# A change to a kernel

A Trainium2 kernel in Tile. Each change is traced through the code before it is run; then its result is given, and at the end why.

## The inputs

From the reference program:

~~~python
D_MODEL = 1024
BATCH = 1
SEQ = 512
DEPTH = 1
GRID_W = 64
CTX_LEN = 256
D_A = D_MODEL
HEAD_A = 64
H_A = D_A // HEAD_A
R_W = 64
R_A = 64
R_G = 128
SHIFT_W = 3
GN_EPS = 64e-5
D_B = D_MODEL
CHUNK = 128
G_B = 8
C_B = D_B // G_B
N_EXP = 16
CAP_FACTOR = 2
D_FF = 2 * D_MODEL
N_RWKV = 3 * D_A + 2 * R_W + 2 * R_A + R_G
N_IN = N_RWKV + 2 * D_B + 2 * D_MODEL
ALPHA = (2 * DEPTH) ** 0.25
BETA = (8 * DEPTH) ** -0.25
LN_EPS = 1e-5
_first_inputs = first_inputs
_narrow_inputs = first_inputs
DEPTH_2 = 2
N_EVEN = (DEPTH_2 + 1) // 2
N_ODD = DEPTH_2 // 2
EPS = 1e-6
DA_HEADS = 4
DA_HEAD_DIM = 64
DA_WIDTH = DA_HEADS * 2 * DA_HEAD_DIM
Q_BLOCK = 128
T5_BUCKETS = 32
T5_MAX_DIST = 128
LRU_WIDTH = D_MODEL // 2
LRU_BLOCKS = 8
LRU_BLOCK = LRU_WIDTH // LRU_BLOCKS
CONV_W = 4
CONV_PAD = (2, 1)
LRU_C = 8.0
EVEN_IN = 4 * DA_WIDTH + 2 * LRU_WIDTH
EVEN_MIX = DA_WIDTH + LRU_WIDTH
NA_HEADS = 16
NA_HEAD_DIM = 64
NA_WIDTH = NA_HEADS * NA_HEAD_DIM
NA_WIN_R = 8
NA_WIN_C = 16
def setup_inputs(seed=0):
    out = dict(first_inputs(seed))
    for name, value in second_inputs(seed + 1).items():
        if name != "x":
            out[name + "_2"] = value
    return out
def setup_inputs(seed=0):
    import zlib
    import numpy as np
    out = dict(_drawn_inputs(seed))
    spreads = {}
    factors = {'ada_b_2': 6.959,
     'norm_g_2': 8.0,
     'final_g_2': 8.519,
     't5_table_2': 8.0,
     'da_lam_2': 8.0,
     'da_subln_g_2': 8.0,
     'lru_conv_b_2': 8.0,
     'lru_w_a_2': 3.358,
     'lru_b_a_2': 47.69,
     'lru_b_x_2': 8.0,
     'na_rpb_2': 8.0}
    for name, (base, spread) in spreads.items():
        noise = np.random.default_rng([zlib.crc32(name.encode()), seed]).standard_normal(out[name].shape)
        drawn = base * np.exp(spread * noise) if base else spread * noise
        out[name] = __import__('jax').numpy.asarray(drawn.astype(out[name].dtype))
    for name, factor in factors.items():
        out[name] = (out[name] * factor).astype(out[name].dtype)
    return out
~~~

## The kernel

This version passes the check below. Parts that the changes do not touch are left out, as marked.

~~~python
import math
from collections import deque
from contextlib import ExitStack
import numpy as np
import concourse.bacc as _bacc
import concourse.bass as bass
import concourse.tile as _tile
from concourse import mybir
from concourse.bass_utils import run_bass_kernel_spmd as _run
F32 = mybir.dt.float32
F32R = mybir.dt.float32r
F16 = mybir.dt.float16
# ... lines 13 to 21 left out
ALPHA = 2.0 ** 0.25
# ... lines 23 to 27 left out
def _consts():
    f = np.float32
    out = {}
    ident = np.eye(128, dtype=f)
# ... lines 32 to 96 left out
    for n, nm in enumerate(("lru_w_a_2", "lru_w_x_2")):
# ... lines 98 to 119 left out
    kk = np.arange(256)
# ... lines 121 to 128 left out
    A = dict(_consts())
# ... lines 130 to 168 left out
def ap_of(view, free):
    return bass.AP(view.tensor, view.offset, [list(view.ap[0])] + [list(f) for f in free])
class K:
    def __init__(self, tc, A, dbg=None):
        self.tc = tc
        self.nc = tc.nc
        self.A = A
# ... lines 176 to 180 left out
    def pool(self, ctx, name, bufs=1, space=None, side=None):
        if side is not None:
            return ctx.enter_context(self.tc.tile_pool(name=name, bufs=bufs, side=side))
        if space is None:
            return ctx.enter_context(self.tc.tile_pool(name=name, bufs=bufs))
        return ctx.enter_context(self.tc.tile_pool(name=name, bufs=bufs, space=space))
    def mm(self, out, lhsT, rhs, start=True, stop=True):
        self.queue(self.nc.tensor.matmul(out, lhsT, rhs, start=start, stop=stop))
        n = math.prod(rhs.shape[1:])
        self.work += max(n * (4 if rhs.dtype == F32 else 1) * lhsT.shape[0] / 128, 48) + 24
    def tp(self, out, in_):
        self.queue(self.nc.tensor.transpose(out, in_, self.cb["ident"]))
        self.work += 280
    def queue(self, ins):
        if self.in_order:
            if self.last is not None:
# ... lines 197 to 217 left out
                nc.vector.scalar_tensor_tensor(t, t, -0.5, x, ALU.mult, ALU.mult)
            nc.vector.scalar_tensor_tensor(out if it == 2 else y, t, 1.5, y, ALU.add, ALU.mult)
    def ln_stats(self, pool, xs, n, eps, tag):
        nc = self.nc
        mv = pool.tile([128, n, 2], F32, name=tag + "mv", tag=tag + "mv")
# ... lines 223 to 229 stand in the diff
        rs = pool.tile([128, n], F32, name=tag + "rs", tag=tag + "rs")
        self.rsqrt(pool, rs, ve, n, tag)
        return mv, rs
    def setup(self, ctx):
        nc, A = self.nc, self.A
        self.per = per = self.pool(ctx, "per")
        cb = per.tile([128, 391], F32, name="cb")
        nc.sync.dma_start(cb, A["c_base"])
        self.cb = {k: cb[:, a:b] for k, (a, b) in CB.items()}
        self.sc = per.tile([128, 8, 32], F32, name="sc")
        with self.tc.tile_pool(name="cvp", bufs=1) as cp:
# ... lines 241 to 243 left out
            nc.scalar.activation(th, cv, AF.Tanh, scale=0.5)
# ... lines 245 to 250 left out
    def rowcast(self, pst, tag, dst, src, idx):
        nc = self.nc
        for h in range(2):
            p = pst.tile([128, 4, 128], F32, "rowc", tag)
            for c in range(4):
                self.mm(p[:, c, :], src[idx(4 * h + c)].to_broadcast([128, 128]), self.cb["ident"])
            nc.scalar.copy(dst[:, 512 * h:512 * h + 512], p.rearrange("p a b -> p (a b)"))
    def layer_norm(self, pool, X, g, b, tag):
        nc = self.nc
        mv, rs = self.ln_stats(pool, [X[:, i, :] for i in range(4)], 4, 1e-5, tag)
        for i in range(4):
            v = X[:, i, :]
            nc.vector.tensor_scalar(v, v, mv[:, i, 0:1], rs[:, i:i + 1], ALU.subtract, ALU.mult)
# ... lines 264 to 289 stand in the diff
    def mods(self, pool, ps, src, blocks, dst, boff, ptag):
        nc = self.nc
        for b in blocks:
            w = pool.tile([128, 8, 512], F32, name="adaw", tag="adaw")
            nc.sync.dma_start(w, src[:, 512 * b:512 * (b + 1)].rearrange("(k p) f -> p k f", p=128))
# ... lines 295 to 301 left out
            for i in range(4):
                self.mm(q[:, i, :], s[:, 128 * i:128 * (i + 1)], self.cb["msel"])
            bb = self.adab[:, boff + 4 * b:boff + 4 * b + 4].unsqueeze(2).to_broadcast([128, 4, 4])
            nc.vector.tensor_tensor(dst[:, 4 * b:4 * b + 4, :], q, bb, ALU.add)
    def mods1(self, pool, ps, src, b, S, ptag):
        nc = self.nc
        p = ps.tile([128, 128], F32, "adap1", ptag)
        cols = src[:, 128 * b:128 * (b + 1)].rearrange("(k p) f -> p k f", p=128)
        for h in range(2):
            w = pool.tile([128, 4, 128], F32, name="adaw1", tag="wst")
# ... lines 312 to 314 left out
        nc.scalar.copy(S, p)
    def mods4(self, ps, S, dst, off, ptag):
        q = ps.tile([128, 4, 4], F32, "adaq4", ptag)
        for i in range(4):
            self.mm(q[:, i, :], S[:, i, :], self.cb["msel"])
        self.nc.vector.tensor_tensor(dst, q, self.adab[:, off:off + 4].unsqueeze(2).to_broadcast([128, 4, 4]), ALU.add)
def body(tc, A, out, dbg=None, upto="all"):
    with ExitStack() as ctx:
# ... lines 323 to 325 left out
        if got is None or upto in ("sgu", "rwkv"):
            return
        xp = k.pool(ctx, "x1p")
        X1 = xp.tile([128, 4, 1024], F32, name="X1")
        H = [xp.tile([128, 8, 512], F32R, name=f"hh{i}") for i in range(2)]
        pst = ps2(k.pool(ctx, "ps2", 1, PSUM), dict(c=4, b=2, g=2))
        st = t2(k, ctx, pst, X1, H, *got, upto)
        if st is not None:
            t3(k, pst, X1, H, out, st, upto)
# ... lines 335 to 338 left out
        p, kk, c = i
        return self.tiles[kk // 4][p, kk % 4, c]
def drain(gen):
    while True:
        try:
            next(gen)
        except StopIteration as e:
            return e.value
def t1(k, ctx, upto):
    nc, A, tc = k.nc, k.A, k.tc
    with ExitStack() as c1:
# ... lines 350 to 353 left out
        pst = ps2(k.pool(c1, "ps1", 1, PSUM))
        HX = [hp.tile([128, 8, 512], F32R, name=f"hx{i}") for i in range(2)]
        wp = k.pool(c1, "wp", 3)
        sp = k.pool(c1, "small", 1)
# ... lines 358 to 366 left out
        def wload(src, n=128, pool=None):
            pool = pool or wp
            H, L = [], []
            for a in (0, 4):
                wl = pool.tile([128, 4, n], F32R, name="wl", tag="wl")
                wh = pool.tile([128, 4, n], F32R, name="wh", tag="wh")
                w = pool.tile([128, 4, n], F32, name="wst", tag="wst")
                nc.sync.dma_start(w, src[:, a:a + 4])
                nc.scalar.copy(wh, w)
                nc.gpsimd.tensor_tensor(wl, w, wh.bitcast(F32), ALU.subtract)
                H.append(wh)
                L.append(wl)
            return Cut(H), Cut(L)
        def gemm3(p, L, R, ls, rs):
            seq = ((0, 0), (0, 1), (1, 0))
            for kk in range(8):
                for n, (a, b) in enumerate(seq):
                    k.mm(p, L[a][ls(kk)], R[b][rs(kk)], kk == 0 and n == 0, kk == 7 and n == 2)
        sl = lambda kk: (slice(None), kk, slice(None))
        def zsteps(ci, c=True, W=None):
            W = W or wload(A["wz"][ci])
# ... lines 388 to 418 left out
        px, pc = zchunk(0)
# ... lines 420 to 423 left out
        px, pc = zchunk(1)
# ... lines 425 to 428 left out
        nc.scalar.activation(SG, SG, AF.Tanh, scale=0.5)
# ... lines 430 to 435 left out
        with k.tc.tile_pool(name="cst", bufs=2) as cst:
            for j in range(8):
                for q in range(2):
                    W = wload(A["wz"][3 + 3 * j + q])
# ... lines 440 to 450 left out
def t1_h(k, pst, HX, HC):
    nc, A = k.nc, k.A
    with ExitStack() as c2:
        ap = k.pool(c2, "adap", 2)
        xp = k.pool(c2, "xp", 1)
        sp = k.pool(c2, "sp", 2)
# ... lines 457 to 463 left out
        for (src, n, H, ci) in ((ct, 2, HC, 1), (xt, 4, HX, 0)):
            mv, rs = k.ln_stats(sp, [src[:, i, :] for i in range(n)], n, 1e-5, f"l{n}")
# ... lines 466 to 479 left out
def t1_sgu(k, pst, zchunk, wload, HX, YS):
    nc, A = k.nc, k.A
    with ExitStack() as c2:
        up = k.pool(c2, "up")
        wvp = k.pool(c2, "wvp", 3)
        sp = k.pool(c2, "usp", 2)
        U = up.tile([128, 8, 512], F32, name="U")
        V = up.tile([128, 4, 1024], F32, name="V")
        rows = up.tile([128, 2, 1024], F32, name="srows")
# ... lines 489 to 493 left out
        for q in range(4):
            W = wload(A["wzv"][q], 256, wvp)
# ... lines 496 to 502 left out
        mv, rs = k.ln_stats(sp, [V[:, i, :] for i in range(4)], 4, 1e-5, "ls")
# ... lines 504 to 519 left out
def t1_rwkv(k, ctx, ch, pst, wp, zsteps, wload, shift, L, YS, YA, GD, PC, upto):
    nc, A = k.nc, k.A
    cb = k.cb
    CH = ExitStack()
    with CH as c2:
# ... lines 525 to 530 left out
        with k.tc.tile_pool(name="mlt", bufs=1) as mp:
# ... lines 532 to 541 left out
        sp = k.pool(c2, "rs", 2)
# ... lines 543 to 558 left out
        SL = [slice(0, 4), slice(4, 8)]
# ... lines 560 to 567 left out
        def weights(j, t):
            js = slice(128 * j, 128 * j + 128)
            for nm, shp, src in (("wa2", [128, 2, 128], A["wa2"][:, :, js]), ("g2", [128, 128], A["g2"][:, js])):
                t[nm] = tp.tile(shp, F32, name=nm, tag=nm, bufs=2)
# ... lines 572 to 579 left out
        def load_k2(j, t):
            pss = pst.tile([128, 6, 2], F32, "ss", "g")
            for i in range(6):
                k.mm(pss[:, i, :], t["sq"][:, 128 * i:128 * i + 128], cb["hsel"])
            ss = sp.tile([128, 12], F32, name="ss", tag="ss")
            nc.vector.tensor_scalar(ss, pss.rearrange("p a b -> p (a b)"), 1e-12, None, ALU.max)
            t["rs"] = rs = sp.tile([128, 12], F32, name="rskk", tag="rskk")
            k.rsqrt(sp, rs, ss, 12, "rk")
            yield 0
        def load_k3(j, t):
            kt, rs = t["k"], t["rs"]
            t["kk"] = kk = tp.tile([128, 768], F32, name="kk", tag="kk", bufs=2)
# ... lines 592 to 622 left out
        def prep(j, t, part, free):
# ... lines 624 to 645 left out
            for s in range(2):
                nc.scalar.activation(sig[:, s, :], pw[s][:, 0, :], AF.Tanh, scale=0.5,
                                     bias=L["a0h"][:, 2 + dirs[s], j:j + 1])
            th = gp.tile([128, 2, 256], F32, name="th", tag="th")
            for s in range(2):
                nc.scalar.activation(th[:, s, :], pw[s][:, 1, :], AF.Tanh, scale=0.5,
                                     bias=L["a0h"][:, dirs[s], j:j + 1])
# ... lines 653 to 660 left out
            E = EP[env["ng"] % 3]
# ... lines 662 to 670 left out
            for h, (a, b) in enumerate(HALF):
# ... lines 672 to 674 left out
                nc.vector.scalar_tensor_tensor(bq, sv(th[a:b]), 1.0, winh(t["kk"], (a, b)), ALU.add, ALU.mult)
                eng.tensor_tensor(kq, sv(kd[a:b]), winh(t["k"], (a, b)), ALU.mult)
                if x:
                    sf = dirs.index(0)
                    ws = slice(256 * sf, 256 * sf + 256)
# ... lines 680 to 684 left out
            def late():
                W = g["W"] = gp.tile([128, 8, 2, 128], F32, name="W", tag="W", bufs=3)
# ... lines 687 to 694 left out
                    eng.tensor_tensor(wv[:, :, :, 0:64], winh(t["kk"], (a, b)), eview(0, 2), ALU.mult)
# ... lines 696 to 698 left out
                LS = g["LS"] = gp.tile([128, 2, 8, 64], F32, name="LS", tag="LS", bufs=3)
# ... lines 700 to 707 left out
                AM = g["AM"] = gp.tile([128, 8, 128], F32, name="AM", tag="AM", bufs=3)
# ... lines 709 to 739 left out
                    t["Y"] = gp.tile([128, 8, 64], F32, name="Y", tag="Y", bufs=2)
# ... lines 741 to 748 left out
        def invert(g, s):
# ... lines 750 to 752 left out
            TT = g["TT"]
# ... lines 754 to 762 left out
            for lv in range(1, 6):
# ... lines 764 to 766 left out
                P = gp.tile([128, 4, 64], F16, name="P", tag=f"P{s}")
# ... lines 768 to 770 left out
                X = gp.tile([128, 2, 4, 64], F16, name="XX", tag=f"XX{s}", bufs=2)
# ... lines 772 to 798 left out
        def chain(j, t, g, part):
            R = t["RX"] if part else t["RC"]
            E, W, AM, LS, TT = g["E"], g["W"], g["AM"], g["LS"], g["TT"]
            for i in range(4):
# ... lines 803 to 820 left out
                if not last:
                    SD = sp.tile([128, 2, 64], F32, name="SD", tag="SD", bufs=1)
                    for s in range(2):
                        col = 1 if dirs[s] else 64
                        for h, (a, b) in enumerate(HALF):
                            nc.scalar.activation(SD[a:b, s, :], R[a:b, us[s], h, :], AF.Copy,
                                                 scale=E[a:b, us[s], col:col + 1])
# ... lines 828 to 848 left out
                    p = pst.tile([128, 2, 64], F32, "ss", "c")
# ... lines 850 to 876 left out
        def finish1(j, t):
            Y = t["Y"]
# ... lines 879 to 887 left out
            rs = sp.tile([128, 8], F32, name="grs", tag="grs")
# ... lines 889 to 891 left out
        def finish2(j, t):
            Y = t["Y"]
# ... lines 894 to 922 left out
                f = wp.tile([128, 4, 128], F32, name="wst", tag="wst").rearrange("p a b -> p (a b)")
# ... lines 924 to 927 left out
        def branch(wn, R, n, cs, g, acc):
            for c in cs:
                W = wload(A[wn][c])
# ... lines 931 to 933 left out
                    f = wp.tile([128, 4, 128], F32, name="wst", tag="wst").rearrange("p a b -> p (a b)")
# ... lines 935 to 946 left out
        def rows(ctx_, nm, n):
            return [ctx_.enter_context(k.tc.tile_pool(name=nm + str(i), bufs=1, side="right"))
                    .tile([128, n, 512], F32R, name=f"{nm}r{i}") for i in range(2)]
        def branch_b(j, t):
            ch.close()
            with ExitStack() as cs:
                R = rows(cs, "wb", 8)
# ... lines 954 to 967 left out
        def mod1(b):
            while pend:
                k.mods4(pst, *pend.pop(), "g")
            if b % 4 == 0:
                env["S"] = tp.tile([128, 4, 128], F32, name="adas4", tag="adas4")
            c = b - 32
            src, n = (A["ada1"], 16 + b) if b < 32 else (A["ada2"][c // 24], c % 24)
# ... lines 975 to 1105 left out
def t2(k, ctx, pst, X1, MG, R7, PC, upto):
    nc, A, tc = k.nc, k.A, k.tc
    cb = k.cb
    R7, c7 = R7
    with ExitStack() as c1:
# ... lines 1111 to 1116 left out
            w = ring[-1].tile([128, 4096], F32, name="ew", tag="ew")
# ... lines 1118 to 1123 left out
        XN = [m.rearrange("p c (i t) -> p i c t", i=4) for m in MG]
        r = {}
        with ExitStack() as c2:
            merge(k, c2, pst, rp, X1, MG, XN, R7, PC, r)
# ... lines 1128 to 1132 left out
        mp = c1.enter_context(tc.tile_pool(name="moe", bufs=1, side="right"))
        sp = c1.enter_context(tc.tile_pool(name="msp2", bufs=2, side="right"))
        XE, SL = {}, {}
        gt = mp.tile([128, 1024], F32, name="gt2")
        GC = mp.tile([128, 16], F32, name="GC")
        aff = mp.tile([128, 4, 16], F32, name="affk")
# ... lines 1139 to 1141 left out
        def slots(q):
            SL[q] = mp.tile([128, 4, 256], F32R, name="SL", tag="SL", bufs=2)
# ... lines 1144 to 1148 left out
        def gather(q):
            XE[q] = mp.tile([128, 8, 256], F32, name="XE", tag="XE", bufs=2)
            for c in range(8):
# ... lines 1152 to 1155 left out
                nc.scalar.activation(XE[q][:, c, :], p, AF.Identity, scale=sc2[:, c:c + 1],
                                     bias=k.mod[:, 24 + c, 0:1])
        def scatter_rows(g):
            S = []
            SF = SL[g // 2].bitcast(F32)
            o = 128 * (g % 2)
            for n in range(2):
                p = pst.tile([128, 512], F32, "sa", "b")
                for i in range(4):
                    ts = slice(128 * i, 128 * i + 128)
                    if n == 0:
                        nc.tensor.transpose(p[:, ts], SF[:, i, o:o + 128], cb["ident"])
                        continue
                    for h in range(2):
                        k.mm(p[64 - 64 * h:128 - 64 * h, ts],
                             SF[:, i, o + 64 * h:o + 64 * h + 64], cb["ident"])
                S.append(sp.tile([128, 512], F32R, name="S", tag=f"S{n}", bufs=1))
                (nc.scalar.copy, nc.vector.tensor_copy)[n](S[n], p)
# ... lines 1174 to 1178 left out
                        k.mm(pg[64 * h:64 * h + 64, n, 0:1], SF[:, i, o + 64 * n:o + 64 * n + 64], aff[:, i, e:e + 1],
                             i == 0, i == 3)
            nc.vector.tensor_copy(GC[:, 2 * g:2 * g + 2], pg[:, :, 0])
            return S
        slots(0)
# ... lines 1184 to 1199 stand in the diff
            for q in range(2):
                ph = []
                for wn in ("e1", "e3"):
                    p = pst.tile([128, 512], F32, "ph", "c")
                    for b in range(2):
                        fs = slice(1024 * q + 512 * b, 1024 * q + 512 * b + 512)
                        w = wtile(A[wn][e][:, fs], 8)
                        for kk in range(8):
                            k.mm(p[64 * b:64 * b + 64, :], XE[e // 4][:, kk, es], w[:, kk, :], kk == 0, kk == 7)
                    ph.append(p)
                hid = sp.tile([128, 512], F32, name="hid", tag="hid", bufs=1)
                nc.scalar.activation(hid, ph[0], AF.Silu)
                nc.vector.tensor_tensor(hid, hid, ph[1], ALU.mult)
                pt = pst.tile([128, 4, 128], F32, "pt", "b")
                for c in range(4):
                    nc.tensor.transpose(pt[:, c, :], hid[:, 128 * c:128 * c + 128], cb["ident"])
# ... lines 1216 to 1220 left out
                if q == 0 and e % 2 == 0:
                    S = scatter_rows(e // 2)
            if e == 11:
                cr.close()
                t3_consts(k, sp.tile([128, 512], F32, name="t3c", tag="hid", bufs=1))
            if e == 12:
                rows = mp.tile([128, 8, 256], F32, name="l2rows", tag="XE", bufs=2)
                rows = rows.rearrange("p (a b) n -> p a (b n)", a=2)
                nc.sync.dma_start(rows, A["rows"][4:6].unsqueeze(0).to_broadcast([128, 2, 1024]))
            py = pst.tile([128, 512], F32, "py", "b")
# ... lines 1231 to 1238 left out
            if lo == 0:
                Y = [[sp.tile([128, 512], F32R, name=f"Y{a}{b}", tag=f"Y{a}{b}", bufs=1) for b in range(2)]
                     for a in range(2)]
            yf = sp.tile([128, 512], F32, name="yf", tag="yf", bufs=1)
            for h in range(2):
                o = 64 * (h ^ lo)
                r_ = slice(o, o + 64)
                nc.vector.scalar_tensor_tensor(yf[r_, :], py[r_, :], GC[r_, e:e + 1], gt[r_, 512 * h:512 * h + 512],
                                               ALU.mult, ALU.mult)
                nc.scalar.copy(Y[0][h][r_, :], yf[r_, :])
# ... lines 1249 to 1284 stand in the diff
    cb = k.cb
    rw = rp.tile([128, 8, 16], F32, name="rw")
    cr = rp.tile([128, 320], F32, name="cr")
    nc.sync.dma_start(rw, A["rw"])
    nc.sync.dma_start(cr, A["c_route"])
# ... lines 1290 to 1293 left out
    wp = c2.enter_context(tc.tile_pool(name="wop", bufs=2, side="right"))
    W7 = [wp.tile([128, 8, 128], F32R, name=f"w7{i}", bufs=1) for i in range(2)]
    WO = [[wp.tile([128, 8, 512], F32R, name=f"wo{h}{i}", bufs=1) for i in range(2)] for h in range(2)]
    def wsplit(n, dst, src):
        f = wp.tile([128, 512], F32, name="wof", tag="wof", bufs=3)
        f = f.rearrange("p (c n) -> p c n", n=dst[0].shape[-1]) if len(dst[0].shape) > 2 else f
        nc.sync.dma_start(f, src)
        nc.scalar.copy(dst[0], f)
        (nc.vector, nc.gpsimd)[n % 2].tensor_tensor(dst[1], f, dst[0].bitcast(F32), ALU.subtract)
# ... lines 1303 to 1306 left out
    for a in (0, 4):
        wsplit(a // 4, [w[:, a:a + 4] for w in W7], A["wa"][a:a + 4, :, 7, :].rearrange("c p n -> p c n"))
    parts = [part(c) for c in range(4)]
    def wo_half(h):
        for kk in range(8):
            wsplit(kk, [w[:, kk, :] for w in WO[h]], A["wo"][128 * kk:128 * kk + 128, 512 * h:512 * h + 512])
    wo_half(0)
    nc.sync.dma_start(X1, A["x"].rearrange("(n p) d -> p n d", p=128))
    rows = wp.tile([128, 2, 1024], F32, name="l1rows", bufs=1)
    nc.sync.dma_start(rows, A["rows"][2:4].unsqueeze(0).to_broadcast([128, 2, 1024]))
    gt = wp.tile([128, 1024], F32, name="gt1", bufs=1)
    k.rowcast(pst, "c", gt, k.mod, lambda c: (slice(None), 16 + c, slice(0, 1)))
    wo_half(1)
    pb = pst.tile([128, 16], F32, "rb", "b")
    for kk in range(8):
# ... lines 1322 to 1325 left out
    for c in range(8):
# ... lines 1327 to 1333 left out
        nc.scalar.activation(MG[0][:, c, :], th, AF.Copy, scale=0.5)
        nc.vector.scalar_tensor_tensor(MG[1][:, c, :], th, 0.5, MG[0][:, c, :].bitcast(F32), ALU.mult, ALU.subtract)
    def logits(i, xf):
        pl = pst.tile([128, 16], F32, "rl", "g")
        hT = wp.tile([128, 8, 128], F32, name="hT", tag="hT")
        for a in (0, 4):
            p = pst.tile([128, 4, 128], F32, "h2t", "b")
            for kk in range(4):
                nc.tensor.transpose(p[:, kk, :], xf[:, 128 * (a + kk):128 * (a + kk) + 128], cb["ident"])
            nc.scalar.copy(hT[:, a:a + 4, :], p)
        for kk in range(8):
# ... lines 1345 to 1347 left out
    for i in range(4):
        ts = slice(128 * i, 128 * i + 128)
        for h in range(2):
            hs = slice(512 * h, 512 * h + 512)
# ... lines 1352 to 1369 left out
def affinity(k, pst, rp, r):
    nc = k.nc
    cb = k.cb
# ... lines 1373 to 1385 left out
        nc.tensor.transpose(pt[:, 128 * i:128 * i + 128], aff[:, i, :], cb["ident"])
# ... lines 1387 to 1394 left out
    for i in range(4):
        nc.tensor.transpose(pm[:, i, :], wk[:, 128 * i:128 * i + 128], cb["ident"][0:16, 0:16])
# ... lines 1397 to 1405 left out
def split2(k, hi, lo, src, scale=None):
    nc = k.nc
    if scale is None:
        nc.scalar.copy(hi, src)
        nc.vector.tensor_tensor(lo, src, hi.bitcast(F32), ALU.subtract)
    else:
        nc.scalar.activation(hi, src, AF.Copy, scale=scale)
        nc.vector.scalar_tensor_tensor(lo, src, scale, hi.bitcast(F32), ALU.mult, ALU.subtract)
def t3_consts(k, tmp):
    nc, A = k.nc, k.A
# ... lines 1416 to 1437 left out
def rstd(k, pool, ss, tag):
    nc = k.nc
    s = pool.tile([128, 1], F32, name="n3s", tag=tag + "s")
    nc.vector.tensor_reduce(s, ss, AX.X, ALU.add)
    nc.vector.tensor_scalar(s, s, 1.0 / 1024, 1e-6, ALU.mult, ALU.add)
    rs = pool.tile([128, 1], F32, name="n3r", tag=tag + "r")
    k.rsqrt(pool, rs, s, 1, tag + "q")
    return rs
def norm_diag(k, pool, ss, n=2):
    dg = pool.tile([128, 128], F32, name="dg", tag="dg", bufs=n)
    k.nc.vector.tensor_scalar(dg, k.cb["ident"], rstd(k, pool, ss, "n3"), None, ALU.mult)
    return dg
def norm_tile(k, pst, hpool, htag, l, X, H, i, dg):
# ... lines 1451 to 1457 stand in the diff
            kk = a + q
            nc.scalar.activation(hf[:, kk, :], p[:, q, :], AF.Identity, scale=k.S1[:, l, kk:kk + 1],
                                 bias=k.mod2[:, l, kk, 2:3])
    hi, lo = (h[:, :, 128 * i:128 * i + 128] for h in H)
    for a, eng in ((0, nc.vector), (4, nc.gpsimd)):
        nc.scalar.copy(hi[:, a:a + 4], hf[:, a:a + 4])
        eng.tensor_tensor(lo[:, a:a + 4], hf[:, a:a + 4], hi[:, a:a + 4].bitcast(F32), ALU.subtract)
class T3:
    def __init__(self, k, ctx, pst):
        self.k, self.pst = k, pst
        self.xs = k.pool(ctx, "dram3", 1, DRAM).tile([512, 1024], F32, name="xsd")
        self.sm = k.pool(ctx, "sm3")
        self.w3 = k.pool(ctx, "w3", 4)
        self.ce = ExitStack()
# ... lines 1472 to 1495 stand in the diff
            self.gemm3(p, W, H, slice(128 * c, 128 * c + 128), slice(None))
            yield c, p
    def row(self, W, H, i):
        p = self.pst.tile([128, 256], F32, "gr", "g")
        self.gemm3(p, H, W, slice(128 * i, 128 * i + 128), slice(None))
# ... lines 1501 to 1506 stand in the diff
        gt = pool.tile([128, 1024], F32, name="gt3", tag="gt3")
# ... lines 1508 to 1522 stand in the diff
        MX = even(k, st, c2, pst, X, H)
        for i in range(4):
            nc.sync.dma_start(X[:, i, :], st.xs.rearrange("(r c) d -> c r d", c=64)[16 * i:16 * i + 16])
        V = k.pool(c2, "oV").tile([128, 4, 1024], F32, name="oV")
        with ExitStack() as c3:
            pp = k.pool(c3, "eproj", 1)
            ss = st.sm.tile([128, 4, 4], F32, name="ss1")
            norm = lambda i: upto != "even" and norm_tile(k, pst, pp, "hf3", 1, X, H, i, st.dg[i])
            W = []
            for h, i in st.project(MX, A["eow"], 0, pp, X, ss):
                if h < 3:
                    continue
                if i == 0:
                    W.append(st.wload(A["ow"][0]))
                st.dg[i] = norm_diag(k, pp, ss[:, i, :], 4)
# ... lines 1538 to 1542 left out
            st.rows(V, W[0], H, 0, 0)
            norm(2)
            st.rows(V, W[0], H, 1, 0)
            norm(3)
            W.append(st.wload(A["ow"][1]))
            for i in range(4):
                if i > 1:
                    st.rows(V, W[0], H, i, 0)
                st.rows(V, W[1], H, i, 1)
        odd(k, st, pst, X, H, MX, V, out)
def even(k, st, c2, pst, X, H):
    nc, A = k.nc, k.A
    cb = k.cb
    ew = iter(range(2, 12))
    wnext = lambda: st.wload(A["ew"][next(ew)])
# ... lines 1558 to 1563 left out
    with st.ce as c3:
        ap, V = st.ap, st.V
# ... lines 1566 to 1574 left out
        for q in range(2):
            for c_, p in chunks(wnext(), H):
                c = 2 * q + c_
                x = lp.tile([128, 512], F32, name="xc", tag="xc", bufs=2)
                nc.scalar.activation(x, p, AF.Identity, scale=cw(2, c), bias=cbias(c))
# ... lines 1580 to 1583 left out
                for d in range(2):
                    for (g, dst, b) in ((0, sa, ba), (1, sx, bx)):
                        z = pst.tile([128, 512], F32, "elg", "b")
                        k.mm(z, wg[:, 8 * g + 4 * d + c, :], x)
                        nc.scalar.activation(dst[:, d, c, :], z, AF.Sigmoid, bias=b(d, c))
# ... lines 1589 to 1591 left out
        def qk(q):
            for c, p in chunks(wnext(), H):
                nc.scalar.activation(Q[:, 2 * q + c, :], p, AF.Copy, scale=0.125)
# ... lines 1595 to 1598 left out
        def gate(dst, q):
            for c, p in chunks(wnext(), H):
                th = dst[:, 2 * q + c, :]
                nc.scalar.activation(th, p, AF.Tanh, scale=0.5)
                nc.vector.scalar_tensor_tensor(th, th, 1.0, p, ALU.add, ALU.mult)
                yield
        def rest():
            yield from qk(1)
# ... lines 1607 to 1612 stand in the diff
            for q in range(2):
                lru(k, lp, sa, sx, d, q)
        MX = []
        by_row = lambda v: v.rearrange("p (r c) -> p r c", r=8)
        place = lambda n: [m[:, n, :].rearrange("p (c r) -> p r c", r=8) for m in MX]
        def mx():
# ... lines 1619 to 1621 left out
            rp = c2.enter_context(k.tc.tile_pool(name="mxr", bufs=1, side="right"))
            MX.extend(rp.tile([128, 8, 512], F32R, name=f"mx{i}") for i in range(2))
        def recurrent(c):
            o = sa[:, 0, c, :]
            nc.vector.tensor_tensor(o, o, GB[:, c, :], ALU.mult)
            split2(k, *place(4 + c), by_row(o), 0.5)
        TB, PT, lgs, late = {}, {}, {}, []
        def logits(h, b):
# ... lines 1630 to 1633 left out
            P = []
            for m in range(2):
                r = slice(64 * m, 64 * m + 64)
# ... lines 1637 to 1642 left out
                nc.scalar.activation(lg, lg, AF.Exp, scale=-1.0, bias=mx_, accum_out=s[:, m:m + 1])
                P.append(lg)
# ... lines 1645 to 1649 left out
        def turn(h, b):
# ... lines 1651 to 1653 left out
            P = lgs.pop((h, b))
            for c in range(4):
                nc.tensor.transpose(p[:, c, :], P[:, 128 * c:128 * c + 128], cb["ident"])
            nc.scalar.copy(PT[h][:, :, 128 * b:128 * b + 128], p)
        def values(h):
            p = pst.tile([128, 512], F32, "av", "c")
            for c in range(4):
                k.mm(p, V[:, c, 128 * h:128 * h + 128], PT[h][:, c, :], c == 0, c == 3)
# ... lines 1662 to 1664 left out
            nc.scalar.activation(sq, p, AF.Square)
            q = pst.tile([128, 4], F32, "oss", "b")
            for c in range(4):
                k.mm(q[:, c:c + 1], sq[:, 128 * c:128 * c + 128], cb["one1"])
            ms = bp.tile([128, 4], F32, name="oms", tag="oms")
            nc.vector.tensor_scalar(ms, q, 1.0 / 128, 1e-6, ALU.mult, ALU.add)
            rs = bp.tile([128, 4], F32, name="ors", tag="ors")
            k.rsqrt(bp, rs, ms, 4, "orq")
            return O, rs
        def output(h, O, rs):
            q = pst.tile([128, 512], F32, "orb", "b")
            for c in range(4):
                k.mm(q[:, 128 * c:128 * c + 128], rs[:, c:c + 1].to_broadcast([128, 128]), cb["ident"])
            nc.vector.scalar_tensor_tensor(O, O, k.subh, q, ALU.mult, ALU.mult)
            nc.vector.tensor_tensor(O, O, GA[:, h, :], ALU.mult)
            split2(k, *place(h), by_row(O))
        items = [(h, b) for h in range(4) for b in range(4)]
        out = []
# ... lines 1683 to 1689 stand in the diff
            turn(h, b)
            if b == 1 and out:
                output(*out.pop())
            if b == 3:
# ... lines 1694 to 1701 stand in the diff
def softplus_neg(k, tmp, out, lam):
    nc = k.nc
    n = lam.shape[-1]
    ab, u, d, s, s2, acc = (tmp[:, n * i:n * i + n] for i in range(6))
    nc.scalar.activation(ab, lam, AF.Abs)
    nc.scalar.activation(u, ab, AF.Exp, scale=-1.0)
# ... lines 1708 to 1718 left out
def lru(k, lp, sa, sx, d, q):
# ... lines 1720 to 1722 left out
    r, s, t = (lp.tile([128, 2, 512], F32, name=n, tag=n) for n in ("lr", "ls", "lt"))
    for c in range(2):
        n = 4 * d + 2 * q + c
        nc.scalar.activation(v[:, c, :], v[:, c, :], AF.Tanh, scale=k.sp4[:, n:n + 1])
    nc.vector.tensor_scalar(r, v, 1e-36, None, ALU.max)
    nc.scalar.activation(r, r, AF.Ln)
    nc.scalar.activation(s, v, AF.Ln, bias=1.0)
    nc.scalar.activation(r, r, AF.Exp, scale=-0.5)
    nc.scalar.activation(s, s, AF.Exp, scale=-1.0)
# ... lines 1732 to 1740 left out
    for c in range(2):
        o = slice(None, None, -1) if d else slice(None)
        nc.vector.tensor_tensor_scan(g[:, c, o], v[:, c, o], g[:, c, o], 0.0, ALU.mult, ALU.add)
def odd(k, st, pst, X, H, MX, V, out):
    nc, A = k.nc, k.A
    with ExitStack() as c3:
        ap = k.pool(c3, "oat", 2)
        bp = k.pool(c3, "oat2", 2)
        for q in range(2, 4):
            W = st.wload(A["ow"][q])
            for i in range(4):
                st.rows(V, W, H, i, q)
        for q in range(4):
            Q, KK, G = (ap.tile([128, 2, 512], F32, name=n, tag=n) for n in ("oQ", "oK", "oG"))
            for c, p in st.chunks(st.wload(A["ow"][4 + 3 * q]), H):
                nc.scalar.activation(Q[:, c, :], p, AF.Copy, scale=0.125)
            for c, p in st.chunks(st.wload(A["ow"][5 + 3 * q]), H):
                nc.scalar.copy(KK[:, c, :], p)
            for c, p in st.chunks(st.wload(A["ow"][6 + 3 * q]), H):
                nc.scalar.activation(G[:, c, :], p, AF.Tanh, scale=0.5)
# ... lines 1761 to 1766 stand in the diff
        nc.sync.dma_start(fg, A["fin"].unsqueeze(0).to_broadcast([128, 1024]))
        ss = st.sm.tile([128, 4, 4], F32, name="ss2")
        for h, i in st.project(MX, A["oow"], 1, pp, X, ss):
            if h == 3:
                rs = rstd(k, pp, ss[:, i, :], "n2")
                nc.vector.scalar_tensor_tensor(X[:, i, :], X[:, i, :], rs, fg, ALU.mult, ALU.mult)
                nc.sync.dma_start(out.rearrange("(r c) d -> c r d", c=64)[16 * i:16 * i + 16], X[:, i, :])
def neighbours(k, pst, bp, Q, KK, V, G, MX, c):
    nc, A = k.nc, k.A
    av = pst.tile([128, 512], F32, "oav", "b")
    P1, P2 = [], []
    for h in range(2):
        P1.append(pst.tile([128, 2, 256], F32, "ol1", "c"))
        P2.append(pst.tile([128, 384], F32, "ol2", "c"))
    for n, (q0, q1, k0, k1) in enumerate(((64, 192, 0, 256), (192, 320, 128, 384), (320, 448, 256, 512),
                                          (0, 64, 0, 128), (448, 512, 384, 512))):
        for h in range(2):
            r = slice(64 * h, 64 * h + 64)
            o = (P1[h][:, 0, :], P1[h][:, 1, :], P2[h][:, 0:256], P2[h][0:64, 256:384], P2[h][64:128, 256:384])[n]
            k.mm(o, Q[r, q0:q1], KK[r, k0:k1])
    for h in range(2):
        hd = 2 * c + h
        r = slice(64 * h, 64 * h + 64)
        hs = slice(64 * hd, 64 * hd + 64)
# ... lines 1791 to 1793 left out
        L = bp.tile([128, 896], F32, name="oL", tag="oL")
# ... lines 1795 to 1798 left out
        for n, (src, o, w, bo) in enumerate(seg):
            nc.vector.tensor_tensor_reduce(L[:, o:o + w], src, bt[:, bo:bo + w], -1.0, 3e38,
                                           ALU.add, ALU.min, mx[:, n:n + 1])
            nc.scalar.activation(L[:, o:o + w], L[:, o:o + w], AF.Exp, scale=-1.0, bias=mx[:, n:n + 1],
                                 accum_out=s4[:, n:n + 1])
        nc.vector.reciprocal(s4, s4)
        for n, (src, o, w, bo) in enumerate(seg):
            nc.vector.tensor_scalar(L[:, o:o + w], L[:, o:o + w], s4[:, n:n + 1], None, ALU.mult)
        PT = bp.tile([128, 7, 128], F32, name="oPT", tag="oPT")
        for (a, n) in ((0, 4), (4, 3)):
            p = pst.tile([128, 4, 128], F32, "otr", "c")
            for i in range(n):
                nc.tensor.transpose(p[:, i, :], L[:, 128 * (a + i):128 * (a + i) + 128], k.cb["ident"])
# ... lines 1812 to 1815 left out
        for n in range(3):
            o = av[r, 64 + 128 * n:192 + 128 * n]
            k.mm(o, V[:, n, hs], PT[:, 2 * n, :], True, False)
            k.mm(o, V[:, n + 1, hs], PT[:, 2 * n + 1, :], False, True)
        k.mm(av[r, 0:64], V[:, 0, hs], PT[:, 6, 0:64])
        k.mm(av[r, 448:512], V[:, 3, hs], PT[:, 6, 64:128])
    o = bp.tile([128, 512], F32, name="oo", tag="oth")
    nc.vector.tensor_tensor(o, av, G, ALU.mult)
    split2(k, MX[0][:, c, :], MX[1][:, c, :], o, 0.5)
class ps2:
    BUFS = dict(g=2, e=2, b=2, c=1, y=1)
    def __init__(self, pool, bufs=None):
        self.pool = pool
        self.bufs = bufs or self.BUFS
    def tile(self, shape, dt, name, tag):
        return self.pool.tile(shape, dt, name=name, tag=tag, bufs=self.bufs[tag])
# ... lines 1832 to 1842 left out
~~~

## The check

Each version is built for the chip and then run in the instruction-level simulator with its race detector on. The run must end, and the outputs must be finite and agree with the reference within bounds. A version can fail by a data race, a semaphore race, a deadlock, NaN or inf, wrong values, a read of memory that it has not written, or a refusal by the build. The simulator fills memory that was never written with NaN and refuses most reads of bytes that still belong to an earlier tile. Tile gives a tile its slot at its first write; tiles of one tag take their slots in the order in which the code first writes them, while other ready work may be reordered; a deadlock over slots is found when the kernel is built. The race detector takes semaphore waits and drains, with what follows from them, as order. Queue order serves between TensorE's matmuls and transposes, except in the row-tile case below; on another engine it does not order a compute instruction's write after an earlier compute instruction's read, whatever the distance. It also counts as data races, when nothing orders them, two engines on one PSUM bank and 32-partition quadrant, reads included; two matmuls from different row tiles of one tiling mode into one bank and quadrant; and two Pool instructions in which different Q7 cores both read or both write the same 16 partitions, the cores being counted from each operand's start partition. A wait on an engine's compute instruction covers its earlier compute instructions. Most reads of SBUF or PSUM bytes last written under another tensor's name are refused, padding included.

## Change 1, to the kernel above

~~~diff
--- before.py
+++ after.py
@@ -223,7 +223,7 @@
         for i, x in enumerate(xs):
             st = pool.tile([128, 2, 6], F32, name=tag + "st", tag=tag + "st")
             for h in range(2):
-                nc.vector.bn_stats(st[:, h, :], x[:, 512 * h:512 * (h + 1)])
+                nc.vector.bn_stats(st[:, h, :], x[h] if isinstance(x, list) else x[:, 512 * h:512 * (h + 1)])
             nc.vector.bn_aggr(mv[:, i, :], st)
         ve = pool.tile([128, n], F32, name=tag + "ve", tag=tag + "ve")
         nc.vector.tensor_scalar(ve, mv[:, :, 1], eps, None, ALU.add)
@@ -264,26 +264,21 @@
             if g is not None:
                 nc.vector.tensor_tensor(v, v, g, ALU.mult)
                 nc.gpsimd.tensor_tensor(v, v, b, ALU.add)
-    def ln_scale(self, pool, v, tag):
-        mv, rs = self.ln_stats(pool, [v], 1, 1e-5, tag)
+    def ln_scale(self, pool, halves, tag):
+        mv, rs = self.ln_stats(pool, [halves], 1, 1e-5, tag)
         nm = pool.tile([128, 1], F32, name=tag + "nm", tag=tag + "nm")
         self.nc.vector.scalar_tensor_tensor(nm, mv[:, 0, 0:1], -1.0, rs, ALU.mult, ALU.mult)
         return rs, nm
-    def ln_apply(self, out, v, rs, nm, act=False):
-        nc = self.nc
-        for h in range(2):
-            hs = slice(512 * h, 512 * h + 512)
-            if h == 0 or act:
-                nc.scalar.activation(out[:, hs], v[:, hs], AF.Identity, scale=rs, bias=nm)
-            else:
-                nc.vector.tensor_scalar(out[:, hs], v[:, hs], rs, nm, ALU.mult, ALU.add)
     def affine(self, v, g, b):
         for h, eng in enumerate((self.nc.gpsimd, self.nc.vector)):
             hs = slice(512 * h, 512 * h + 512)
             eng.tensor_tensor(v[:, hs], v[:, hs], g[:, hs], ALU.mult)
             eng.tensor_tensor(v[:, hs], v[:, hs], b[:, hs], ALU.add)
     def ln_norm(self, pool, out, v, tag):
-        self.ln_apply(out, v, *self.ln_scale(pool, v, tag))
+        nc = self.nc
+        rs, nm = self.ln_scale(pool, [v[:, 0:512], v[:, 512:1024]], tag)
+        nc.scalar.activation(out[:, 0:512], v[:, 0:512], AF.Identity, scale=rs, bias=nm)
+        nc.vector.tensor_scalar(out[:, 512:1024], v[:, 512:1024], rs, nm, ALU.mult, ALU.add)
     def ln_tile(self, pool, v, g, b, tag):
         self.ln_norm(pool, v, v, tag)
         self.affine(v, g, b)
@@ -1184,16 +1179,13 @@
         gather(0)
         k.rowcast(pst, "c", gt, k.mod, lambda c: (slice(None), 40 + c, slice(0, 1)))
         S = Y = rows = None
-        def add(i, first):
-            for h in range(2):
-                p = pst.tile([128, 512], F32, "pc", "g")
-                for n in range(2):
-                    k.mm(p, S[h][:, 128 * i:128 * i + 128], Y[n][h], n == 0, n == 1)
-                a = X1[:, i, 512 * h:512 * h + 512]
-                if first:
-                    nc.vector.scalar_tensor_tensor(a, a, ALPHA, p, ALU.mult, ALU.add)
-                else:
-                    nc.vector.tensor_tensor(a, a, p, ALU.add)
+        def scatter(i, h, tag, x=None):
+            p = pst.tile([128, 512], F32, "pc", tag)
+            for n in range(2):
+                k.mm(p, S[h][:, 128 * i:128 * i + 128], Y[n][h], n == 0, n == 1 and x is None)
+            if x is not None:
+                k.mm(p, cb["ident"], x, False, True)
+            return p
         for e in range(16):
             es = slice(64 * (e % 4), 64 * (e % 4) + 64)
             HT = sp.tile([128, 16, 64], F32, name="HT", tag="HT")
@@ -1249,36 +1241,51 @@
                 nc.gpsimd.tensor_tensor(Y[1][h][r_, :], yf[r_, :], Y[0][h][r_, :].bitcast(F32), ALU.subtract)
             if lo == 0:
                 continue
-            for i in range(4 if e < 15 else 0):
-                add(i, e == 1)
+            if e == 15:
+                break
+            for i in range(4):
+                for h in range(2):
+                    p = scatter(i, h, "g")
+                    a = X1[:, i, 512 * h:512 * h + 512]
+                    if e == 1:
+                        nc.vector.scalar_tensor_tensor(a, a, ALPHA, p, ALU.mult, ALU.add)
+                    else:
+                        nc.vector.tensor_tensor(a, a, p, ALU.add)
         cw.close()
         st = T3(k, ctx, pst)
-        W = [st.wload(A["ew"][q]) for q in range(2)]
+        ws = st.wfetch(A["ew"][0])
+        W = []
+        sums = {}
+        j = mp.tile([128, 8, 256], F32, name="sqj", tag="XE", bufs=2).rearrange("p a b -> p (a b)")
         def stage(n, i):
             x = X1[:, i, :]
             if n == 0:
-                add(i, False)
-                st.ln[i] = k.ln_scale(sp, x, "l2")
+                sums[i] = [scatter(i, h, "c", x[:, 512 * h:512 * h + 512]) for h in range(2)]
+                st.ln[i] = k.ln_scale(sp, sums[i], "l2")
             elif n == 1:
-                k.ln_apply(x, x, *st.ln[i], True)
+                for h in range(2):
+                    nc.scalar.activation(x[:, 512 * h:512 * h + 512], sums[i][h], AF.Identity, scale=st.ln[i][0],
+                                         bias=st.ln[i][1])
                 k.affine(x, rows[:, 0, :], rows[:, 1, :])
                 k.dump(f"x2_{i}", x)
                 nc.sync.dma_start(st.xs[128 * i:128 * i + 128, :], x)
             elif n == 2:
-                ss = sp.tile([128, 2], F32, name="ss0", tag="ss0")
-                for h in range(2):
-                    j = sp.tile([128, 512], F32, name="sqj", tag="hid", bufs=1)
-                    nc.scalar.activation(j, x[:, 512 * h:512 * h + 512], AF.Square, accum_out=ss[:, h:h + 1])
+                ss = sp.tile([128, 1], F32, name="ss0", tag="ss0")
+                nc.scalar.activation(j[:, 0:1024], x, AF.Square, accum_out=ss)
                 st.dg[i] = norm_diag(k, sp, ss)
             elif n == 3:
                 norm_tile(k, pst, mp, "SL", 0, X1, MG, i, st.dg[i])
             elif upto != "t2":
-                st.rows(st.V, W[0], MG, i, 0)
-                st.rows(st.V, W[1], MG, i, 1)
+                for q in range(2):
+                    st.rows(st.V, W[q], MG, i, q)
         for s in range(8):
             for n in range(4, -1, -1):
                 if 0 <= s - n < 4:
                     stage(n, s - n)
+            if s == 1:
+                W.append(st.wsplit(ws))
+            if s == 2:
+                W.append(st.wload(A["ew"][1]))
     return None if upto == "t2" else st
 def merge(k, c2, pst, rp, X1, MG, XN, R7, PC, r):
     nc, A, tc = k.nc, k.A, k.tc
@@ -1451,7 +1458,7 @@
     nc = k.nc
     hf = hpool.tile([128, 4, 256], F32, name="hf3", tag=htag, bufs=2).rearrange("p a (b t) -> p (a b) t", t=128)
     for a in (0, 4):
-        p = pst.tile([128, 4, 128], F32, "h3", "c")
+        p = pst.tile([128, 4, 128], F32, "h3", "b")
         for q in range(4):
             k.mm(p[:, q, :], X[:, i, 128 * (a + q):128 * (a + q) + 128], dg)
         for q in range(4):
@@ -1472,24 +1479,31 @@
         ctx.enter_context(self.ce)
         self.ap = k.pool(self.ce, "eat")
         self.V = self.ap.tile([128, 4, 512], F32, name="V")
-        self.ln, self.dg = {}, {}
-    def wload(self, src):
+        self.ln, self.dg, self.begun = {}, {}, []
+    def wfetch(self, src):
+        ws = []
+        for a in (0, 4):
+            ws.append(self.w3.tile([128, 4, 256], F32, name="wst", tag="wst", bufs=2))
+            self.k.nc.sync.dma_start(ws[-1], src[:, a:a + 4])
+        return ws
+    def wsplit(self, ws):
         nc = self.k.nc
         Hs, Ls = [], []
-        for a in (0, 4):
+        for w in ws:
             wl = self.w3.tile([128, 4, 256], F32R, name="wl", tag="wl")
             wh = self.w3.tile([128, 4, 256], F32R, name="wh", tag="wh")
-            w = self.w3.tile([128, 4, 256], F32, name="wst", tag="wst", bufs=2)
-            nc.sync.dma_start(w, src[:, a:a + 4])
             nc.scalar.copy(wh, w)
             nc.gpsimd.tensor_tensor(wl, w, wh.bitcast(F32), ALU.subtract)
             Hs.append(wh)
             Ls.append(wl)
         return Cut(Hs), Cut(Ls)
-    def gemm3(self, p, Lh, R, ls, rs):
-        for kk in range(8):
+    def wload(self, src):
+        return self.wsplit(self.wfetch(src))
+    def gemm3(self, p, Lh, R, ls, rs, kks=range(8), start=True, stop=True):
+        for kk in kks:
             for n, (a, b) in enumerate(((0, 0), (0, 1), (1, 0))):
-                self.k.mm(p, Lh[a][:, kk, ls], R[b][:, kk, rs], kk == 0 and n == 0, kk == 7 and n == 2)
+                self.k.mm(p, Lh[a][:, kk, ls], R[b][:, kk, rs], start and kk == kks[0] and n == 0,
+                          stop and kk == kks[-1] and n == 2)
     def chunks(self, W, H):
         for c in range(2):
             p = self.pst.tile([128, 512], F32, "gm", "g")
@@ -1501,6 +1515,12 @@
         return p
     def rows(self, V, W, H, i, q):
         self.k.nc.scalar.copy(V[:, i, 256 * q:256 * q + 256], self.row(W, H, i))
+    def begin(self, tag):
+        i = len(self.begun)
+        p = self.pst.tile([128, 256], F32, "gr", tag)
+        W, MX, kks = self.first
+        self.gemm3(p, MX, W, slice(128 * i, 128 * i + 128), slice(None), kks, stop=False)
+        self.begun.append(p)
     def project(self, MX, src, l, pool, dst, ss):
         k = self.k
         nc = k.nc
@@ -1508,15 +1528,21 @@
         k.rowcast(self.pst, "b", gt, k.mod2[:, l], lambda c: (slice(None), 16 + c, slice(2, 3)))
         for h in range(4):
             hs = slice(256 * h, 256 * h + 256)
-            W = self.wload(src[h])
+            W = self.wload(src[h]) if h else self.first[0]
             for i in range(4):
-                p = self.row(W, MX, i)
+                if h or i >= len(self.begun):
+                    p = self.row(W, MX, i)
+                else:
+                    p = self.begun[i]
+                    kks = [q for q in range(8) if q not in self.first[2]]
+                    self.gemm3(p, MX, W, slice(128 * i, 128 * i + 128), slice(None), kks, start=False)
                 t = pool.tile([128, 256], F32, name="prt", tag="prt", bufs=2)
                 nc.vector.tensor_tensor(t, p, gt[:, hs], ALU.mult)
                 nc.vector.tensor_tensor(dst[:, i, hs], dst[:, i, hs], t, ALU.add)
                 j = pool.tile([128, 256], F32, name="prj", tag="prj", bufs=2)
                 nc.scalar.activation(j, dst[:, i, hs], AF.Square, accum_out=ss[:, i, h:h + 1])
                 yield h, i
+        self.begun = []
 def t3(k, pst, X, H, out, st, upto):
     nc, A, tc = k.nc, k.A, k.tc
     with ExitStack() as c2:
@@ -1607,6 +1633,9 @@
             for q in range(2):
                 yield from gate(GB, q)
                 yield from gate(GA, q)
+            st.first = st.wload(A["eow"][0]), MX, (4, 5, 6, 7, 0, 1)
+            while True:
+                yield
         drain(qk(0))
         fill = rest()
         for d in range(2):
@@ -1683,7 +1712,9 @@
         for n in range(16 + AHEAD):
             if n < 16:
                 logits(*items[n])
-            next(fill, None)
+            next(fill)
+            if n in (12, 14, 15, 16):
+                st.begin("g" if n < 15 else "c")
             if n < AHEAD:
                 continue
             h, b = items[n - AHEAD]
@@ -1694,8 +1725,8 @@
                 if not MX:
                     mx()
                 out.append((h, *values(h)))
-            if n in (8, 9, 11, 12):
-                recurrent((8, 9, 11, 12).index(n))
+            if n in (8, 9, 10, 11):
+                recurrent((8, 9, 10, 11).index(n))
         output(*out.pop())
     return MX
 AHEAD = 2
@@ -1761,6 +1792,7 @@
                 nc.vector.scalar_tensor_tensor(G[:, c, :], G[:, c, :], 1.0, p, ALU.add, ALU.mult)
             for c in range(2):
                 neighbours(k, pst, bp, Q[:, c, :], KK[:, c, :], V, G[:, c, :], MX, 2 * q + c)
+    st.first = st.wload(A["oow"][0]), MX, range(8)
     with ExitStack() as c3:
         pp = k.pool(c3, "oproj", 1)
         fg = pp.tile([128, 1024], F32, name="fg")
~~~

### Trace

1. Hunks in order.
   - `ln_stats`: accepts a list of halves.
   - `ln_scale` takes halves; `ln_apply` is deleted and its two writes go inline into `ln_norm`.
   - t2: `add` becomes `scatter(i, h, tag, x)`, PSUM tag "g" or "c", with an optional third matmul of `ident` against X1.
   - t2 tail: expert loop breaks at e=15; `ws`, `W`, `sums`, `j` (mp tag "XE"), `ss0` now [128,1]; weight splits at s=1 and s=2.
   - `norm_tile`: PSUM tag "c" to "b".
   - T3: `wfetch`/`wsplit`/`wload`, `gemm3` with `kks,start,stop`, `begin`, `begun`; `project` takes `self.first`.
   - even: `st.first` set inside `rest()`, endless yields, `begin` at n=12,14,15,16, `recurrent` at 8..11.
   - odd: `st.first` with `range(8)`.

2. `x[h] if isinstance(x, list)`. In `layer_norm`, `t1_h` and `t1_sgu` the elements are APs, so the old slice remains. In stage 0 the elements are PSUM tiles [128,512] F32. `bn_stats` then has one PSUM tensor input and an SBUF output, which the Trainium skill's PSUM page permits for VectorE. `ln_norm` passes two SBUF halves and writes half 0 on ScalarE and half 1 on VectorE, exactly what `ln_apply` did with act False. The printed calls of `ln_apply` are all removed; unprinted callers cannot be checked.

3. `scatter` at e<15: two F32R matmuls, flags (n==0, n==1 and x is None), so stop falls on n=1. The additions into X1 are the old ones, with ALPHA at e=1. At e=15, lo=1, so the `continue` is not taken and `break` leaves the loop after the Y writes. S (made at e=14 by `scatter_rows(7)`) and Y still hold the last group.
   Stage 0: start on n=0, none on n=1, then `k.mm(p, cb["ident"], x, False, True)`. Product is ident.T @ x = x, so p = X1 + contribution; ALPHA was already applied at e=1, so the sum is right. Both operands of that matmul are F32, K=128, N=512, one bank. Each matmul has a matching dtype pair, and accumulation is in FP32 PSUM, so mixing across the group changes nothing.

4. Slots of "c" in stages: t2's PSUM has `dict(c=4, b=2, g=2)`. s=0: stage 0(0) takes two c slots. s=1: stage 1(0) reads them, then stage 0(1) takes two more. s=2: stage 1(1), then stage 0(2) needs the first pair, already read by the two activations of stage 1(0). s=3 likewise; s=4 does stage 1(3). At most four are live. Does anything else in the pipeline take "c"? `norm_tile` did, and is moved to "b"; rows take "g". Two tiles per norm in "b" with two slots, each read and released. No cycle appears.

5. Two engines on one bank? VectorE's `bn_stats` and ScalarE's activation read the same sums tile. The activation needs `rs`, which follows from `bn_aggr` over both halves, so it is ordered after both reads. PE's read of x precedes ScalarE's overwrite of x because the activation reads the finished p. `st.ln[i]` lives from s=i to s=i+1, and stage 1(i) precedes stage 0(i+1) in code; sp gives two slots.

6. `j` takes tag "XE", bufs=2. The sequence is XE0, XE1, XE2, XE3, l2rows, sqj. Would sqj need the slot of l2rows, still read by `affine`? With l2rows in the place XE2 left, sqj waits for XE3, whose last reads are the e=15 hidden matmuls, before stage 0. XE3 is read at e=12 before the l2rows line, so it is ahead in the order. `j[:, 0:1024]` is only written. Width is 2048, so the slice is in bounds. `ss` [128,1] is filled by `accum_out`; `rstd` reduces one element, giving the whole row's sum. This closes without a fault.

7. Weights: `wfetch(ew[0])` fills both "wst" slots; `wsplit` at s=1 releases them; `wload(ew[1])` at s=2 refills. wl/wh have 4 slots, two per weight. First use is stage 4 at s=4, when W has two entries. No fetch intervenes between the first fetch and its split, so no slot cycle.

8. Does `st.first` exist at n=12? `rest()` yields `qk(1)`, then four gates of two yields each. `qk` is partly left out; its four missing lines leave room for the K loop and two yields, thus four in all for two chunks each. Then 4+8=12 yields serve n=0..11, and the next at n=12 runs the assignment and stops in the endless loop. Fewer yields would set it earlier; only more would be a fault, and ten weights (range(2,12)) fit 2 lru, 4 qk, 4 gates. `next(fill)` never ends through n=17.

9. Does `begin` read unwritten MX rows? `kks=(4,5,6,7,0,1)`. `mx()` runs at n=5 (item 3, b=3), filling the same list. `recurrent(0..3)` run at n=8,9,10,11: rows 4..7. GB chunks 2,3 are written at n=8,9, before `recurrent(2)` at 10 and `recurrent(3)` at 11. Head 0: values n=5, output n=7. Head 1: values n=9, output at item 9, n=11. So rows 0 and 1 are written by n=11, before `begin` at n=12. Rows 2 and 3 come at n=15 and after the loop; `project` adds `[2,3]` later. GA heads 0,1 are written at n=6,7, with `next(fill)` ahead of `output` in the trip.

10. Accumulation: `begin` starts at kk=4 only, never stops; `project` passes start=False and kks [2,3], stopping at kk=3. Each begun tile has its own bank, so no other `first_mm` clears its bits, as the Trainium skill's PSUM page requires. i=0..3 come from `len(self.begun)`, matching project's i.

11. Slots held: "g" at n=12 and n=14, then both gone until `project`. The gates ended at n=11, so `chunks` no longer needs "g". The tags of `logits` and `turn` are left out. If `logits` used "g", n=15 would be stuck; that cannot be settled from the print, though "c" is taken only after the last `logits` at n=15, which suggests logits use "c". At n=16 two "c" remain for the rest, with `av` at n=17 needing one. `output` and `oss` use "b". After even, `rowcast` uses "b", then h=0 consumes all four begun tiles before any `row` asks for "g". No printed cycle.

12. w3 across the border: `eow[0]` loads at n=12 into the slots of the GB(1) weight, already used; GA(1)'s pair frees after n=11. `project` loads eow[1] at h=1, as the order was before. w3 and pst outlive `st.ce`. `self.begun = []` runs when the loop exhausts the generator, so odd finds it empty and uses `row` for every i with `first[0]`. `range(8)[0]` and `[-1]` index normally.

13. Weighing: no printed line fails. The riskiest new access is `begin` at n=12 reading MX rows 0, 1 and 4..7; `if n in (8, 9, 10, 11):` and the head-1 output at n=11 close it. The remaining doubt is the unprinted PSUM tags in `logits` and `turn`. The forecast is a pass.

Verdict before the run: it passes the check (chance of passing: 84 in 100).

### Result

The version passed the check.

## Why change 1 passed

A near version read memory that it had not written, or went out of bounds:

~~~text
RuntimeError: Attempt to read data for sbuf tensor mx0_25847 (id: 2713) accessed memory that's potentially conflicting with
  - sx_25099 (line 1600, 
~~~

From that version to this one:

~~~diff
--- before.py
+++ after.py
@@ -1726,6 +1726,6 @@
                     mx()
                 out.append((h, *values(h)))
-            if n in (8, 9, 11, 12):
-                recurrent((8, 9, 11, 12).index(n))
+            if n in (8, 9, 10, 11):
+                recurrent((8, 9, 10, 11).index(n))
         output(*out.pop())
     return MX
~~~

The easiest place to break is the early start of the projection. `st.begin` first runs at n=12 and sits above `recurrent` in the trip. It multiplies MX rows `(4, 5, 6, 7, 0, 1)`.

Rows 4 to 7 come from `split2(k, *place(4 + c), by_row(o), 0.5)`. With `if n in (8, 9, 10, 11):` row 7 is written at n=11, one trip earlier. Rows 0 and 1 come from `output` at n=7 and n=11. Rows 2 and 3 come later, and `project` adds them through `kks`.

The near version differs only in `(8, 9, 11, 12)`. There `recurrent(3)` runs at n=12, after `begin` in the same trip, so row 7 is read first. The message fits: a read of `mx0` met bytes still counted to `sx`, whose space `mx0` likely reuses; the message does not name the row.

The rule is the check's: most reads of bytes last written under another tensor's name are refused. In the kernel before the change the late `recurrent(3)` was harmless, because no matmul read MX until `project`, after the loop.

On a chip. No chip run of this version is shown, and a pass in the simulator leaves that open.

The trace in hindsight. The forecast was right. Step 9 decided it: it placed rows 4 to 7 at n=8 to 11 and rows 0 and 1 by n=11, all before `begin` at n=12. Recounted, these trips hold, as do the slot counts in steps 4, 7 and 11. 

Step 8 rests on left-out lines of `qk` for its four yields; step 9's gate trips depend on it. Step 11 left the PSUM tags of `logits` and `turn` open. The pass settles that `st.first` exists in time and that no slot deadlock arises; it does not show the tags.

To carry over. When part of an accumulation is moved ahead into a loop, list for each early index the trip that writes it, and check whether the write stands above or below the new read within the same trip.
